# A change to a kernel

A Trainium2 kernel in raw Bass. Each change is traced through the code before it is run; then its result is given, and at the end why.

## The inputs

From the reference program:

~~~python
D_MODEL = 1024
BATCH = 1
SEQ = 256
DEPTH = 2
PL_DIM = 256
N_EVEN = (DEPTH + 1) // 2
N_ODD = DEPTH // 2
CONV_A_WIDTH = D_MODEL
CONV_A_KERNEL = 3
GDN_HEADS = 8
GDN_HEAD_DIM = 128
GDN_WIDTH = GDN_HEADS * GDN_HEAD_DIM
GDN_CONV_KERNEL = 4
GDN_CHUNK = 64
HGRN_HEAD_DIM = 128
HGRN_WIDTH = 2 * D_MODEL
HGRN_HEADS = HGRN_WIDTH // HGRN_HEAD_DIM
HGRN_CHUNK = 32
EVEN_IN = 4 * CONV_A_WIDTH + 4 * GDN_WIDTH + 2 * GDN_HEADS
EVEN_MIX = CONV_A_WIDTH + GDN_WIDTH
ODD_IN = 4 * HGRN_WIDTH
ODD_MIX = HGRN_WIDTH
DEEPNORM_ALPHA = (2.0 * DEPTH) ** 0.25
DEEPNORM_BETA = (8.0 * DEPTH) ** -0.25
NORM_EPS = 1e-5
DEPTH_2 = 1
N_MIXERS = 3
RMS_EPS = 1e-6
BLOCK = 128
NEG = -1e30
SWA_HEAD_DIM = 64
SWA_HEADS = D_MODEL // SWA_HEAD_DIM
SWA_KV_HEADS = SWA_HEADS // 8
SWA_GROUP = SWA_HEADS // SWA_KV_HEADS
WINDOW = 128
SB_HEAD_DIM = 64
SB_HEADS = D_MODEL // SB_HEAD_DIM
RET_QK_DIM = 256
RET_HEADS = D_MODEL // RET_QK_DIM
RET_V_DIM = 2 * RET_QK_DIM
D_FF = 4 * D_MODEL
def setup_inputs(seed=0):
    out = dict(first_inputs(seed))
    for name, value in second_inputs(seed + 1).items():
        if name != "x":
            out[name + "_2"] = value
    return out
def setup_inputs(seed=0):
    import zlib
    import numpy as np
    out = dict(_drawn_inputs(seed))
    spreads = {}
    factors = {'gdn_norm_g': 8.0,
     'lower_bounds': 8.0,
     'hgrn_norm_g': 8.0,
     'attn_norm_2': 6.432,
     'mlp_norm_2': 9.416,
     'final_norm_2': 8.113,
     'swa_sinks_2': 8.0}
    for name, (base, spread) in spreads.items():
        noise = np.random.default_rng([zlib.crc32(name.encode()), seed]).standard_normal(out[name].shape)
        drawn = base * np.exp(spread * noise) if base else spread * noise
        out[name] = __import__('jax').numpy.asarray(drawn.astype(out[name].dtype))
    for name, factor in factors.items():
        out[name] = (out[name] * factor).astype(out[name].dtype)
    return out
~~~

## The kernel

This version passes the check below. Parts that the changes do not touch are left out, as marked.

~~~python
from contextlib import ExitStack
import concourse.bass as bass
from concourse import mybir
F32 = mybir.dt.float32
F32R = mybir.dt.float32r
I32 = mybir.dt.int32
ALU = mybir.AluOpType
ACT = mybir.ActivationFunctionType
AX_X = mybir.AxisListType.X
P = 128
T = 256
NT = T // P
D = 1024
KT = D // P
COLS = 512
RAWK = 4
SPLK = 2
NRAW = 6
NSPL = 6
# ... lines 20 to 25 left out
EPS = 1e-5
# ... lines 27 to 40 left out
GD_COLUMNS = {"gd_q": 0, "gd_k": 1, "gd_v": 2, "gd_z": 3}
HG_PARTS = ("hg_f", "hg_q", "hg_v", "hg_z")
HG_COLUMNS = {"hg_q": 0, "hg_f": 1, "hg_v": 2, "hg_z": 3}
SKEW = 10
# ... lines 45 to 49 left out
def load_list():
    def chunks(name, first, n):
        return [(name, first + i, 0, half) for i in range(n) for half in range(2)]
    def out_projection(name):
        first = [(name, c, 0, half) for c in range(2) for half in range(2)]
# ... lines 55 to 66 left out
FIRST_SPLIT = {}
# ... lines 68 to 96 left out
Q_SPREAD = 128.0
# ... lines 98 to 103 left out
OUT = ("out_even", "out_odd")
def part_count(layer, first, second):
    return 4 * layer + 2 * first + second + 1
def build(nc, a, consts, out):
    with ExitStack() as ctx:
        def sem(name):
            return ctx.enter_context(nc.semaphore(name))
        def sb(name, shape, dt=F32, stack=ctx):
            return stack.enter_context(nc.sbuf_tensor(name, shape, dt))
# ... lines 113 to 119 left out
        xtok = sb("xtok", [P, NT, D])
# ... lines 121 to 134 left out
        after = con[:, C_AFTER:C_AFTER + P]
# ... lines 136 to 138 left out
        pick = {s: con[:, C_PICK + 192 * i:C_PICK + 192 * (i + 1)].bitcast(I32) for i, s in enumerate((1, 4, 16))}
        pick_half = con[:, C_PICK + 3 * 192:C_DIST].bitcast(I32)
        ndist = con[:, C_DIST:C_DIST + 3 * P]
        with ExitStack() as ph:
# ... lines 143 to 151 left out
            gt = sb("gt", [P, 9, NT, GH], stack=ph)
            kn = sb("kn", [P, 4, NT, GH], stack=ph)
# ... lines 154 to 177 left out
        zt = sb("zt", [P, NT, D])
        gb = sb("gb", [P, 2, D])
        eg = sb("eg", [P, 2, COLS])
        xf = sb("xf", [P, 2, 2 * T])
        ptk = sb("ptk", [P, NT, T])
        p_hi = sb("p_hi", [P, NT, T], F32R)
# ... lines 184 to 189 stand in the diff
            ka = sb("ka", [P, 2, T], stack=ph)
            va = sb("va", [P, 2, P], stack=ph)
            dg = sb("dg", [P, 2, 4 * P], stack=ph)
            rsum = sb("rsum", [P, 2, 4], stack=ph)
            sink_row = sb("sink_row", [P, AH], stack=ph)
            nsink = sb("nsink", [P, AH], stack=ph)
# ... lines 196 to 198 left out
        def act_tiles(c):
            hi, lo, b = ((ya_hi, ya_lo, 0), (yb_hi, yb_lo, 8))[c // 2] if c < 4 else (ac_hi, ac_lo, 16)
            return hi[:, 4 * c - b:4 * c - b + 4, :], lo[:, 4 * c - b:4 * c - b + 4, :]
        DB = [[ctx.enter_context(nc.psum_tensor(f"dense{i}{j}", [P, 512], F32)) for j in range(2)] for i in range(2)]
        low_banks = ctx.enter_context(nc.psum_tensor("bank01", [P, 1024], F32))
        SB = [low_banks[:, 0:512], low_banks[:, 512:1024]]
# ... lines 205 to 209 left out
        split_used = sem("split_used")
# ... lines 211 to 218 left out
        norm_rows = sem("norm_rows")
        p_loaded = sem("p_loaded")
        stored = sem("stored")
# ... lines 222 to 267 left out
        mean_done = sem("mean_done")
        rstd_done = sem("rstd_done")
# ... lines 270 to 309 left out
        att_pt = sem("att_pt")
        att_scale = sem("att_scale")
        att_root = sem("att_root")
        att_o = sem("att_o")
        att_hi = sem("att_hi")
        att_ready = sem("att_ready")
# ... lines 316 to 321 stand in the diff
            return DB[PAIR[(name, i)]]
        def unit_slot(u):
            return raw[:, u % NRAW, :]
        def weights(c, part):
            name, i, g, half = c
            k0 = (g * KT + half * RAWK + part * SPLK) * P
            def rows(w, n=SPLK):
# ... lines 329 to 331 left out
            if name in GD_COLUMNS:
                first = (4 + GD_COLUMNS[name]) * D + i * 2 * P
                return wide(a["w_in_even"][0][:, first:first + 2 * P])
            if name == "hcbz":
                return rows(a["w_in_even"][0][:, 0:4 * D]).rearrange("p k (s c) -> p k s c", s=4)[:, :, :, i * P:(i + 1) * P]
            if name in HG_COLUMNS:
                first = HG_COLUMNS[name] * 2 * D + i * 2 * P
                return wide(a["w_in_odd"][0][:, first:first + 2 * P])
            if name == "pl":
                return a["w_pl"][i][part * P:(part + 1) * P, :].rearrange("(k p) c -> p k c", p=P)
            tensor, layer, col = {"out_even": ("w_out_even", 0, i), "out_odd": ("w_out_odd", 0, i), "gate": ("w_pl_gate", i // 2, i % 2),
                                  "q_att": ("swa_w_qkv_2", 0, i), "o_att": ("swa_w_o_2", 0, i),
                                  "up": ("mlp_w_up_2", 0, i), "down": ("mlp_w_down_2", 0, i)}[name]
            w = a[tensor][layer]
            return rows(w[:, col * COLS:(col + 1) * COLS])
# ... lines 347 to 357 left out
        def _(sp):
            def load_x(c):
                cols = slice(c * COLS, (c + 1) * COLS)
                for i in range(NT):
                    sp.dma_start(xtok[:, i, cols], a["x"][0, i * P:(i + 1) * P, cols]).then_inc(x_loaded[c], 16)
            load_x(0)
            for u in range(SPLITS):
# ... lines 365 to 367 left out
                if u == NRAW:
                    for row, name in ((CONV_A, "conv_a_w"), (LB, "lower_bounds"), (LNG, "ln_g"), (LNB, "ln_b"), (ATTN, "attn_norm_2"),
# ... lines 370 to 372 left out
                        sp.dma_start(GAF[row:row + src.shape[0], 1, 0:P], src).then_inc(stacks_loaded, 16)
                if u >= NRAW:
                    sp.wait_ge(lo_done, u - NRAW + 1)
                dst = raw[:, slot, :]
                if c[0] == "kv_att":
                    k0 = (c[3] * RAWK + part * SPLK) * P
                    w = a["swa_w_qkv_2"][0][k0:k0 + SPLK * P, AH * AD:AH * AD + 2 * P]
                    w = w.rearrange("(k p) c -> p k c", p=P)
                    d = dst.rearrange("p (k c) -> p k c", k=SPLK)
                    for j in range(4):
                        sp.dma_start(d[:, :, j * AD:(j + 1) * AD], w[:, :, (j // 2) * AD:(j // 2 + 1) * AD]).then_inc(raw_ready[slot], 16)
                    for r in range(2):
                        sp.dma_start(d[:, :, (2 + r) * P:(3 + r) * P], w[:, :, P:2 * P]).then_inc(raw_ready[slot], 16)
                elif c[0] == "hcbz":
                    d, w = dst.rearrange("p (k s c) -> p k s c", k=SPLK, s=4), weights(c, part)
                    for k in range(SPLK):
                        sp.dma_start(d[:, k], w[:, k]).then_inc(raw_ready[slot], 16)
# ... lines 390 to 398 stand in the diff
                pool.wait_ge(att_root, t + 1)
                if t - 1 > 0:
                    pool.wait_ge(att_t, t - 1)
                pool.tensor_tensor(dg[:, t % 2, :].rearrange("p (u c) -> p u c", u=4), ident.unsqueeze(1).broadcast_to([P, 4, P]),
                                   rsum[:, t % 2, :].unsqueeze(2).broadcast_to([P, 4, P]), ALU.mult).then_inc(att_scale, 1)
            for u in range(SPLITS):
                pool.wait_ge(hi_done, u + 1)
                if u >= NSPL:
                    pool.wait_ge(split_used, u - NSPL + 1)
                slot, half = u % NSPL, SPLK * COLS // 2
                first = half if u < FIRST_SPLIT[("up", 0, 0)] else 0
                if first:
                    pool.tensor_tensor(wlo[:, slot, 0:half], unit_slot(u)[:, 0:half], whi[:, slot, 0:half].bitcast(F32), ALU.subtract)
                pool.tensor_tensor(wlo[:, slot, first:2 * half], unit_slot(u)[:, first:2 * half], whi[:, slot, first:2 * half].bitcast(F32),
                                   ALU.subtract).then_inc(lo_done, 1)
                beside = u - FIRST_SPLIT[("q_att", 1, 0)] - AHEAD
                if 1 <= beside < 3:
                    scales(beside - 1)
# ... lines 417 to 422 stand in the diff
            def group_start(name, i):
                if BEFORE[(name, i)] > 0:
                    pe.wait_ge(pair_free[PAIR[(name, i)]], BEFORE[(name, i)])
            def three(out_, lw, rw, start, stop, l_cols=None):
                (lh, ll), (rh, rl_) = lw, rw
                pe.matmul(out_, lh, rh, start=start, stop=False, skip_group_check=True)
                pe.matmul(out_, lh, rl_, start=False, stop=False, skip_group_check=True)
                return pe.matmul(out_, ll, rh, start=False, stop=stop, skip_group_check=True)
            def unit_ready(u=None):
                if u is None:
                    u = at["unit"]
                    at["unit"] += 1
                pe.wait_ge(lo_done, u + 1)
                slot = u % NSPL
                return (whi[:, slot, :].rearrange("p (k c) -> p k c", k=SPLK), wlo[:, slot, :].rearrange("p (k c) -> p k c", k=SPLK))
            def feature_unit(name, i, q, xh, xl, tiles=4):
                if q == 0:
                    group_start(name, i)
                wh, wl = unit_ready()
                bank = pair_of(name, i)
                for kk in range(SPLK):
                    k = q * SPLK + kk
                    for t in range(tiles):
                        cols = slice(t * P, (t + 1) * P)
                        last = three(bank[t // 2][:, (t % 2) * T:(t % 2 + 1) * T], (wh[:, kk, cols], wl[:, kk, cols]),
                                     (xh[:, k, :], xl[:, k, :]), start=(k == 0 and t % 2 == 0), stop=(k == KT - 1))
                return last
            def token_unit(name, i, q, xh, xl, start, stop):
                wh, wl = unit_ready()
                bank = pair_of(name, i)
                for kk in range(SPLK):
                    k = q * SPLK + kk
                    for t in range(NT):
                        tok = slice(t * P, (t + 1) * P)
                        last = three(bank[t][:, :], (xh[:, k, tok], xl[:, k, tok]), (wh[:, kk, :], wl[:, kk, :]),
                                     start=start and kk == 0, stop=stop and kk == SPLK - 1)
                return last
            def dense_feature(name, i, q, xh, xl):
                feature_unit(name, i, q, xh, xl).then_inc(split_used, 1)
            def transposes(name, first, src, source_ready, counts, halves=range(2)):
                for c in halves:
                    pe.wait_ge(source_ready, counts[c])
                    group_start(name, first + c)
                    bank = pair_of(name, first + c)
# ... lines 467 to 472 left out
            def token_half(u, bank, t, q, xh, xl, start, stop):
                wh, wl = unit_ready(u)
                tok = slice(t * P, (t + 1) * P)
# ... lines 476 to 493 left out
            def layer_tail(layer):
                first = at["unit"] - SKEW
                at["unit"] = FIRST_SPLIT[("gate", 2 * layer, 0)] + 8
                for t in range(NT):
                    for n in range(SKEW, 16):
# ... lines 499 to 502 left out
                        if t == 1:
                            last.then_inc(split_used, 1)
# ... lines 505 to 511 left out
                for k in range(2):
                    wh, wl = unit_ready(first + 16 + k)
                    for t in range(NT):
                        tok = slice(t * P, (t + 1) * P)
                        for c in range(2):
                            cols = slice(c * COLS, (c + 1) * COLS)
                            w = [x[:, :, :].rearrange("p k c -> p (k c)")[:, cols] for x in (wh, wl)]
                            last = three(SB[2 * t + c][:, :], (p_hi[:, k, tok], p_lo[:, k, tok]), w, start=(k == 0), stop=(k == 1))
                    last.then_inc(split_used, 1)
                for c in range(2):
                    for t in range(NT):
                        for q in range(4):
                            pe.wait_ge(ln_ready, part_count(layer, t, q // 2))
                            last = token_half(first + 18 + 4 * c + q, pair_of(OUT[layer], c)[t], t, q, ya_hi, ya_lo, q == 0, q == 3)
                            if t == 1:
                                last.then_inc(split_used, 1)
# ... lines 528 to 557 left out
            def wide_unit(half, bank, xh, xl, tokens_out=False, u=None):
# ... lines 559 to 562 left out
                wh, wl = [w[:, u % NSPL, :].rearrange("p (k c) -> p k c", k=4) for w in (whi, wlo)]
                for kk in range(4):
                    k = 4 * half + kk
                    for j in range(2):
                        cols = slice(j * P, (j + 1) * P)
# ... lines 568 to 573 left out
            def gd_dense(n):
# ... lines 575 to 580 left out
                wide_unit(half, pair_of(group, p)[1 if part in ("gd_q", "gd_z") else 0], x_hi, x_lo).then_inc(split_used, 1)
# ... lines 582 to 593 left out
            def unit(g_buf, u):
# ... lines 595 to 597 left out
            def gdn(half, s):
                for g in range(2):
# ... lines 600 to 602 left out
                    tok = slice(g * P, (g + 1) * P)
# ... lines 604 to 671 left out
            def out_unit(name, n):
# ... lines 673 to 681 left out
                token_unit(name, c, q, xh, xl, g == 0 and q == 0, g == 1 and q == 3).then_inc(split_used, 1)
# ... lines 683 to 707 left out
            def hg_dense(g):
# ... lines 709 to 717 left out
                if g == 1:
                    last.then_inc(split_used, 2)
                elif g != 2:
                    last.then_inc(split_used, 1)
# ... lines 722 to 796 left out
            pe.wait_ge(rstd_done, 1)
# ... lines 798 to 800 left out
            for q in range(4):
                wh, wl = unit_ready()
                for kk in range(SPLK):
                    k = q * SPLK + kk
                    for t in range(2):
                        cols = slice(t * P, (t + 1) * P)
# ... lines 807 to 810 left out
                last.then_inc(split_used, 1)
            def o_unit(c, q):
# ... lines 813 to 815 left out
                token_unit("o_att", c, q, ya_hi, ya_lo, q == 0, q == 3).then_inc(split_used, 1)
            dense_feature("q_att", 1, 0, x_hi, x_lo)
            for t in range(11):
# ... lines 819 to 848 left out
                if t >= 3:
# ... lines 850 to 853 left out
                    v = slice((r // 4) * AD, (r // 4 + 1) * AD)
                    for j in range(2):
                        part = slice(j * AD, (j + 1) * AD)
# ... lines 857 to 861 left out
            for c, q in ((1, 1), (0, 2), (0, 3), (1, 2), (1, 3)):
                o_unit(c, q)
                if (c, q) == (1, 2):
                    transposes("mlp_t", 0, xtok, r_done, [2], range(1))
            for c in range(8):
                for q in range(4):
                    if c == 0:
                        pe.wait_ge(x_ready, 4 + q + 1)
                    dense_feature("up", c, q, x_hi, x_lo)
                    if c == 0 and q == 0:
                        transposes("mlp_t", 0, xtok, r_done, [2, 4], range(1, 2))
# ... lines 873 to 894 stand in the diff
            raised = {}
            at = {"unit": 0}
            def link(ins, sem_=act_chain):
                ins.then_inc(sem_, 1)
                settle(sem_)
            def settle(sem_):
                raised[id(sem_)] = raised.get(id(sem_), 0) + 1
                act.wait_ge(sem_, raised[id(sem_)])
            def tables(name):
                if at.get("tables") != name:
                    at["tables"] = name
                    act.preload_act_table_set(name)
            def split_until(end):
                while at["unit"] < min(end, SPLITS):
                    u = at["unit"]
                    act.wait_ge(raw_ready[u % NRAW], ready_at[u])
                    if u >= NSPL:
                        act.wait_ge(split_used, u - NSPL + 1)
                        act.wait_ge(lo_done, u - NSPL + 1)
                    act.activation(whi[:, u % NSPL, :], unit_slot(u), ACT.Copy).then_inc(hi_done, 1)
                    at["unit"] += 1
            def group_ready(name, i):
                if (name, i) in UNITS_DONE:
                    act.wait_ge(split_used, UNITS_DONE[(name, i)])
                else:
                    act.wait_ge(turned, TURNED[(name, i)])
            def take_hi(src, hi, base, parts=range(4)):
                for b in parts:
                    act.wait_ge(xf_done, base + b + 1)
                    act.activation(hi[:, 2 * b:2 * b + 2, :], src[:, b % 2, :].rearrange("p (k t) -> p k t", k=2), ACT.Copy).then_inc(xhi_done, 1)
                    settle(xhi_done)
            def take_p(layer):
                act.wait_ge(p_t, layer + 1)
                act.activation(p_hi[:, :, :], SB[0][:, :].rearrange("p (k t) -> p k t", k=2), ACT.Copy).then_inc(p_hi_done, 1)
                settle(p_hi_done)
            def load_rows(layer):
                act.dma_start(ptk[:, :, :], a["p"][layer, 0].rearrange("(t p) c -> p t c", p=P)).then_inc(p_loaded, 16)
                act.dma_start(gb[:, 0, :], a["ln_g"][layer:layer + 1, :].broadcast_to([P, D])).then_inc(norm_rows, 16)
                act.dma_start(gb[:, 1, :], a["ln_b"][layer:layer + 1, :].broadcast_to([P, D])).then_inc(norm_rows, 16)
            def rstd(n, eps):
                tables(LOG_TABLES)
                act.wait_ge(mean_done, n + 1)
                link(act.activation(mv[:, :, 2:3], mv[:, :, 1:2], ACT.Ln, bias=eps))
                act.activation(mv[:, :, 2:3], mv[:, :, 2:3], ACT.Exp, scale=-0.5).then_inc(rstd_done, 1)
                settle(rstd_done)
            act.dma_start(con[:, 0:C_NEG], consts[:, 0:C_NEG]).then_inc(consts_loaded, 16)
            act.dma_start(tail_w[:, :, :], a["w_in_even"][0][:, 8 * D:8 * D + 16].rearrange("(k p) c -> p k c", p=P)).then_inc(tail_loaded, 16)
# ... lines 942 to 950 left out
            act.activation(tail_hi[:, :, :], tail_w[:, :, :], ACT.Copy).then_inc(tail_split, 1)
            settle(tail_split)
            def gates():
                act.wait_ge(tail_turned, 1)
                act.activation(gt[:, 0:2, :, :].rearrange("p s t h -> p t s h"),
                    SB[1][:, T:T + 32].rearrange("p (t s h) -> p t s h", t=2, s=2), ACT.Copy).then_inc(tail_copied, 1)
# ... lines 957 to 968 left out
            def conv_taps(p, part):
# ... lines 970 to 976 left out
                for i in range(2):
                    w = 3 * 24 + GD_COLUMNS["gd_" + part] * GH + 2 * p + i
                    cols = slice(i * T, (i + 1) * T)
                    act.activation(cv[:, si, cols], bank[:, cols], ACT.Identity, scale=colA[:, w:w + 1]).then_inc(conv_tap, 1)
# ... lines 981 to 995 left out
            def key_norms(half):
# ... lines 997 to 1000 left out
                act.activation(kn[:, 3, :, hh], kn[:, 1, :, hh], ACT.Exp, scale=-1.0).then_inc(k_norms, 1)
                settle(k_norms)
            def gdn(half, s):
                for g in range(2):
# ... lines 1005 to 1014 left out
                    if s == 18:
                        act.wait_ge(gdn_vector, dve_step(half, 17, 0))
                        hh = 4 * half + 2 * g
                        link(act.activation(B[:, :].rearrange("p (h t) -> p h t", h=2), qT[:, hh:hh + 2, :], ACT.Square,
                                            scale=(EPS * P * Q_SPREAD) ** 0.5))
# ... lines 1020 to 1023 left out
                    if s == 20:
                        act.wait_ge(gdn_products, pe_step(half, 20, g))
                        link(act.activation(B[:, :], B[:, :], ACT.Ln, scale=1.0 / P, bias=EPS * Q_SPREAD * 1e-6))
                        act.activation(B[:, :], B[:, :], ACT.Exp, scale=-0.5).then_inc(gdn_rstd, 1)
                        settle(gdn_rstd)
                if s == 20:
                    for g in range(2):
                        act.wait_ge(gdn_vector, dve_step(half, 20, g))
                        hh = 4 * half + 2 * g
                        act.activation(yb_hi[:, hh:hh + 2, :], VB[:, g, :].rearrange("p (h t) -> p h t", h=2), ACT.Copy).then_inc(gdn_hi, 1)
                        settle(gdn_hi)
            def ya(j):
# ... lines 1036 to 1039 left out
                act.activation(hs[:, :], bank[0][:, 0:T], ACT.Copy).then_inc(h_copied, 1)
# ... lines 1041 to 1043 left out
            def ya_first(j):
# ... lines 1045 to 1048 left out
                act.activation(yf[:, :], pair_of("hcbz", j)[0][:, T:2 * T], ACT.Identity, scale=colB[:, w:w + 1]).then_inc(ya_tap, 1)
                settle(ya_tap)
            def ya_high(j):
                act.wait_ge(ya_done, j + 1)
                act.activation(ya_hi[:, j, :], pair_of("hcbz", j)[1][:, 0:T], ACT.Copy).then_inc(ya_hi_done, 1)
                settle(ya_hi_done)
            for n in range(GD_STEPS):
# ... lines 1056 to 1073 left out
                if n == 4:
                    act.wait_ge(tail_out, 1)
                    act.activation(hs[0:16, :], SB[1][0:16, 0:T], ACT.Copy).then_inc(tail_rows, 1)
# ... lines 1077 to 1108 left out
            def tile_rstd(layer, t):
                act.wait_ge(ln_mean, 2 * layer + t + 1)
                link(act.activation(mv[:, t, 2:3], mv[:, t, 1:2], ACT.Ln, bias=EPS))
                act.activation(mv[:, t, 2:3], mv[:, t, 2:3], ACT.Exp, scale=-0.5).then_inc(ln_rstd, 1)
                settle(ln_rstd)
            def ln_high(layer, t):
                for c in range(2):
                    act.wait_ge(ln_turned, part_count(layer, t, c))
                    act.activation(ya_hi[:, 4 * c:4 * c + 4, t * P:(t + 1) * P], pair_of(OUT[layer], c)[t][:, :].rearrange("p (k t) -> p k t", k=4),
                        ACT.Copy).then_inc(ln_hi, 1)
                    settle(ln_hi)
            def gate_at(layer, c, t):
# ... lines 1121 to 1123 left out
                else:
                    act.wait_ge(split_used, FIRST_SPLIT[("gate", 2 * layer + c, 0)] + 4)
                if 4 * layer + n - 1 > 0:
                    act.wait_ge(x2_done, 4 * layer + n - 1)
                act.activation(eg[:, n % 2, :], pair_of(OUT[layer], c)[t][:, :], ACT.Tanh, scale=0.5).then_inc(gate_tanh, 1)
                settle(gate_tanh)
            def x2_high(layer, c, t):
                act.wait_ge(x2_turned, part_count(layer, c, t))
                bank, tok = pair_of(OUT[layer], c)[t], slice(t * P, (t + 1) * P)
                if layer == 0:
                    act.activation(x_hi[:, 4 * c:4 * c + 4, tok], bank[:, :].rearrange("p (k t) -> p k t", k=4), ACT.Copy).then_inc(x2_hi, 1)
# ... lines 1135 to 1140 left out
            def layer_end(layer):
                first = FIRST_SPLIT[(OUT[layer], 0, 0)]
# ... lines 1143 to 1168 left out
            def hg_forget(p):
# ... lines 1170 to 1174 left out
                for i in range(2):
                    h, cols = 2 * p + i, slice(i * T, (i + 1) * T)
                    act.activation(bank[:, cols], fth[:, cols], ACT.Identity, scale=lbc[:, 5, h:h + 1], bias=lbc[:, 4, h:h + 1]).then_inc(hg_decay, 1)
                    settle(hg_decay)
                for i in range(2):
                    h, cols = 2 * p + i, slice(i * T, (i + 1) * T)
# ... lines 1181 to 1185 left out
            def hg_move(p, n):
# ... lines 1187 to 1190 left out
                act.activation(ranked(p, n + 1)[:, :, :, 0:s], hw[:, n % 2, :].rearrange("p (m b c) -> p m b c", b=2, c=8 * s)[:, :, :, 0:s],
                               ACT.Copy).then_inc(hg_moved, 1)
                settle(hg_moved)
            def hg_value(p):
# ... lines 1195 to 1197 left out
                act.activation(vtok[:, p % 2, :], pair_of("vz", p)[0][:, :], ACT.Copy).then_inc(hg_v, 1)
# ... lines 1199 to 1212 left out
            def hg_root(p):
# ... lines 1214 to 1216 left out
                act.activation(SB[3][:, :], SB[3][:, :], ACT.Exp, scale=-0.5).then_inc(hg_rs, 1)
                settle(hg_rs)
                tables(SILU_TABLES)
            def hg_high(p):
                act.wait_ge(hg_y, p + 1)
                hi = (ya_hi, yb_hi)[p // 4]
                act.activation(hi[:, 2 * (p % 4):2 * (p % 4) + 2, :], SB[3][:, :].rearrange("p (h t) -> p h t", h=2), ACT.Copy).then_inc(hg_hi, 1)
# ... lines 1224 to 1254 left out
            act.dma_start(gb[:, 0, :], a["final_norm_2"].rearrange("(o n) -> o n", o=1).broadcast_to([P, D])).then_inc(norm_rows, 16)
            split_until(FIRST_SPLIT[("q_att", 1, 0)] + AHEAD)
            for t in range(11):
# ... lines 1258 to 1270 left out
                if 2 <= t < 10:
# ... lines 1272 to 1274 left out
                    link(act.activation(pt[:, t % 2, 0:4 * P], SB[2][:, :], ACT.Copy))
                    act.activation(pt[:, t % 2, 4 * P:6 * P], SB[3][:, 0:2 * P], ACT.Copy).then_inc(att_pt, 1)
                    settle(att_pt)
                if t >= 3:
                    act.wait_ge(att_o, t - 2)
                    act.activation(ya_hi[:, t - 3, :], SB[(t - 3) % 2][:, 0:T], ACT.Copy).then_inc(att_hi, 1)
# ... lines 1281 to 1284 left out
            for c in range(8):
                split_until(FIRST_SPLIT[("up", c, 0)] + 4 + AHEAD)
                bank = pair_of("up", c)
                for b in range(2):
                    act.wait_ge(relu_done, 2 * c + b + 1)
                    link(act.activation(bank[b][:, :], bank[b][:, :], ACT.Square))
                    act.activation(act_tiles(c)[0][:, 2 * b:2 * b + 2, :], bank[b][:, :].rearrange("p (k t) -> p k t", k=2), ACT.Copy).then_inc(a_hi_done, 1)
                    settle(a_hi_done)
            split_until(SPLITS)
            for i in range(NT):
                act.wait_ge(mean_done, 3 + i)
# ... lines 1296 to 1305 stand in the diff
            raised = {}
            def link(ins, sem_=vec_chain):
                ins.then_inc(sem_, 1)
                settle(sem_)
            def settle(sem_):
                raised[id(sem_)] = raised.get(id(sem_), 0) + 1
                vec.wait_ge(sem_, raised[id(sem_)])
            def group_ready(name, i):
                if (name, i) in UNITS_DONE:
                    vec.wait_ge(split_used, UNITS_DONE[(name, i)])
                else:
                    vec.wait_ge(turned, TURNED[(name, i)])
            def free(name, i):
                vec.sem_inc(pair_free[PAIR[(name, i)]], 1)
            def take(name, first, src, hi, lo, base, gain=None, offset=None, parts=range(4)):
# ... lines 1321 to 1325 left out
                for b in parts:
                    c, half = b // 2, b % 2
                    if half == 0:
                        group_ready(name, first + c)
                    bank = pair_of(name, first + c)[half]
# ... lines 1331 to 1333 left out
                    else:
                        for j in range(2):
# ... lines 1336 to 1340 left out
                            else:
                                link(vec.tensor_scalar(o, i_, colB[:, gain + k:gain + k + 1], colB[:, offset + k:offset + k + 1],
                                    ALU.mult, ALU.add), sig)
                    if half == 1:
                        free(name, first + c)
                    if b > parts[0]:
                        low(b - 1)
                low(parts[-1])
            take("x_t", 0, xf0, x_hi, x_lo, 0, parts=range(2))
            take("x_t", 0, xf0, x_hi, x_lo, 0, parts=range(2, 4))
# ... lines 1351 to 1356 left out
            def gates():
# ... lines 1358 to 1367 left out
                vec.scalar_tensor_tensor(gt[:, 5, :, :], gt[:, 5, :, :], -1.0,
                    gate_rows[:, 0, :].unsqueeze(1).broadcast_to([P, NT, GH]), ALU.mult, ALU.mult).then_inc(gates_ready, 1)
# ... lines 1370 to 1417 left out
            def gdn(half, s):
                for g in range(2):
# ... lines 1420 to 1449 left out
                    elif s < 16:
# ... lines 1451 to 1460 left out
                        else:
                            o = columns(XT[:, g, :], lv, 1) if s == 15 else columns(XN[:, g, :], lv, 0)
                            vec.tensor_tensor(o, B[:, 0:256].rearrange("p (n r) -> p n r", r=lv), o, ALU.add).then_inc(gdn_vector, 1)
# ... lines 1464 to 1556 left out
            def part_stats(c, i):
                link(vec.bn_stats(stats[:, i, c, :], xtok[:, i, c * COLS:(c + 1) * COLS]))
            def residual(name, alpha, turn=None):
                for c in range(2):
                    group_ready(name, c)
                    bank = pair_of(name, c)
                    for i in range(NT):
                        o = xtok[:, i, c * COLS:(c + 1) * COLS]
                        vec.scalar_tensor_tensor(o, o, alpha, bank[i][:, :], ALU.mult, ALU.add).then_inc(r_done, 1)
# ... lines 1566 to 1571 left out
            def row_stats(squares):
                for i in range(NT):
                    link(vec.bn_aggr(mv[:, i, 0:2], stats[:, i, :, :].rearrange("p c s -> p (c s)")), mean_done if i and not squares else vec_chain)
                if squares:
                    link(vec.tensor_tensor(mv[:, :, 3:4], mv[:, :, 0:1], mv[:, :, 0:1], ALU.mult))
                    vec.tensor_tensor(mv[:, :, 1:2], mv[:, :, 1:2], mv[:, :, 3:4], ALU.add).then_inc(mean_done, 1)
                    settle(mean_done)
            def out_residual(layer, t):
                for c in range(2):
                    if t == 0:
                        vec.wait_ge(out_half, 2 * layer + c + 1)
                    else:
                        vec.wait_ge(split_used, FIRST_SPLIT[(OUT[layer], 0, 0)] + 14 + 2 * c)
                    bank, cols = pair_of(OUT[layer], c)[t], slice(c * COLS, (c + 1) * COLS)
# ... lines 1586 to 1588 left out
            def ln_gain(layer, t):
                vec.wait_ge(norm_rows, 32 * (layer + 1))
                for c in range(2):
                    bank, cols = pair_of(OUT[layer], c)[t], slice(c * COLS, (c + 1) * COLS)
                    link(vec.scalar_tensor_tensor(bank[:, :], bank[:, :], mv[:, t, 0:1], gb[:, 0, cols], ALU.subtract, ALU.mult))
            def ln_offset(layer, t):
                vec.wait_ge(ln_rstd, 2 * layer + t + 1)
                for c in range(2):
                    bank, cols = pair_of(OUT[layer], c)[t], slice(c * COLS, (c + 1) * COLS)
                    link(vec.scalar_tensor_tensor(xtok[:, t, cols], bank[:, :], mv[:, t, 2:3], gb[:, 1, cols], ALU.mult, ALU.add), ln_done)
            def ln_low(layer, t):
                for c in range(2):
                    vec.wait_ge(ln_hi, part_count(layer, t, c))
                    four_, tok = slice(4 * c, 4 * c + 4), slice(t * P, (t + 1) * P)
                    vec.tensor_tensor(ya_lo[:, four_, tok], pair_of(OUT[layer], c)[t][:, :].rearrange("p (k t) -> p k t", k=4),
                        ya_hi[:, four_, tok].bitcast(F32), ALU.subtract).then_inc(ln_ready, 1)
                    settle(ln_ready)
            def gated(layer, c, t):
                n = 2 * c + t
                vec.wait_ge(gate_tanh, 4 * layer + n + 1)
                vec.wait_ge(split_used, FIRST_SPLIT[("pl", layer, 0)] + 2)
# ... lines 1610 to 1614 left out
            def x2_low(layer, c, t):
                vec.wait_ge(x2_hi, part_count(layer, c, t))
                bank, tok = pair_of(OUT[layer], c)[t], slice(t * P, (t + 1) * P)
# ... lines 1618 to 1679 left out
            def hg_blocks(p, n):
                s, par = 4 ** n, p % 2
                f = decays(p, s).rearrange("p (m b t) -> p m b t", b=2, t=4)
                three = hw[:, n % 2, :].rearrange("p (m b c) -> p m b c", b=2, c=8 * s)[:, :, :, s:4 * s]
# ... lines 1684 to 1721 left out
            for g in range(HG_STEPS):
# ... lines 1723 to 1738 left out
                for p in range(HH // 2):
# ... lines 1740 to 1748 left out
                    if r == 17:
                        vec.wait_ge(hg_hi, p + 1)
                        hi, lo = ((ya_hi, ya_lo), (yb_hi, yb_lo))[p // 4]
                        tiles = slice(2 * (p % 4), 2 * (p % 4) + 2)
# ... lines 1753 to 1776 left out
            vec.tensor_scalar(va[:, 1, :], bank[1][:, P:2 * P], mv[:, 1, 2:3], None, ALU.mult).then_inc(att_in, 1)
# ... lines 1778 to 1781 left out
            def scores(t):
# ... lines 1783 to 1787 left out
                for j in range(2):
                    link(vec.scalar_tensor_tensor(lg[:, t % 3, 3 * j * P:3 * (j + 1) * P], ndist, 2.0 ** (-8.0 * (2 * t + j + 1) / AH),
                        bank[j][:, 0:3 * P], ALU.mult, ALU.add))
# ... lines 1791 to 1797 left out
                vec.tensor_tensor(ex, two[0], ng, ALU.add).then_inc(att_neg, 1)
                settle(att_neg)
            def scales(t):
                par = t % 2
                vec.wait_ge(att_exp, t + 1)
                link(vec.tensor_tensor(st_att[:, par, 3, :], st_att[:, par, 3, :], st_att[:, par, 2, :], ALU.add))
# ... lines 1804 to 1819 left out
            residual("o_att", 1.0, turn=lambda c: take("mlp_t", 0, xf, x_hi, x_lo, 4, MLPN, parts=range(2 * c, 2 * c + 2)))
            row_stats(True)
            take_root_row(2)
            for c in range(8):
                group_ready("up", c)
                bank = pair_of("up", c)
                for b in range(2):
                    tiles = bank[b][:, :].rearrange("p (k t) -> p k t", k=2)
                    vec.scalar_tensor_tensor(tiles, tiles, 0.0, root[:, :].unsqueeze(1).broadcast_to([P, 2, T]), ALU.max, ALU.mult).then_inc(relu_done, 1)
                    settle(relu_done)
                hi, lo = act_tiles(c)
                for b in range(2):
                    vec.wait_ge(a_hi_done, 2 * c + b + 1)
                    two = slice(2 * b, 2 * b + 2)
                    vec.tensor_tensor(lo[:, two, :], bank[b][:, :].rearrange("p (k t) -> p k t", k=2), hi[:, two, :].bitcast(F32),
# ... lines 1835 to 1857 stand in the diff
    out = np.zeros((P, C_ALL), np.float32)
    out[:, C_ID:C_ID + P] = i == j
    out[:, C_UPTO:C_UPTO + P] = i <= j
    out[:, C_AFTER:C_AFTER + P] = i > j
    out[:, C_ONES:C_ONES + P] = 1
    for n, s in enumerate(LEVELS):
# ... lines 1864 to 1867 left out
    for n, s in enumerate((1, 4, 16)):
# ... lines 1869 to 1882 left out
def kernel(**inputs):
# ... lines 1884 to 1896 left out
    out = nc.dram_tensor("out_0_dram", (1, T, D), F32, kind="ExternalOutput").ap()
# ... lines 1898 to 1900 left out
~~~

## The check

Each version is built for the chip and then run in the instruction-level simulator with its race detector on. The run must end, and the outputs must be finite and agree with the reference within bounds. A version can fail by a data race, a semaphore race, a deadlock, NaN or inf, wrong values, a read of memory that it has not written, or a refusal by the build. The simulator fills memory that was never written with NaN and refuses most reads of bytes that still belong to an earlier tile.

## Change 1, to the kernel above

~~~diff
--- before.py
+++ after.py
@@ -184,6 +184,7 @@
         p_lo = sb("p_lo", [P, NT, T], F32R)
         stats = sb("stats", [P, NT, 2, 6])
         mv = sb("mv", [P, NT, 4])
+        half_stats = sb("half_stats", [P, 4, 6])
         root = sb("root", [P, T])
         with ExitStack() as ph:
             qa = sb("qa", [P, KT, T], stack=ph)
@@ -316,6 +317,9 @@
         relu_done = sem("relu_done")
         a_hi_done = sem("a_hi_done")
         a_ready = sem("a_ready")
+        down_part = sem("down_part")
+        end_sum = sem("end_sum")
+        end_gain = sem("end_gain")
         final_done = sem("final_done")
         vec_chain, act_chain = sem("vec_chain"), sem("act_chain")
         def pair_of(name, i):
@@ -390,9 +394,12 @@
                 else:
                     w = weights(c, part)
                     sp.dma_start(dst.rearrange("p (k c) -> p k c", k=w.shape[1]), w).then_inc(raw_ready[slot], 16)
-            for i in range(NT):
-                sp.wait_ge(final_done, 2 * i + 1)
-                sp.dma_start(out[0, i * P:(i + 1) * P, 0:COLS], zt[:, i, 0:COLS]).then_inc(stored, 16)
+            for c in range(2):
+                cols = slice(c * COLS, (c + 1) * COLS)
+                sp.wait_ge(final_done, c + 1)
+                sp.dma_start(out[0, 0:P, cols], zt[:, 0, cols]).then_inc(stored, 16)
+            sp.wait_ge(final_done, 3)
+            sp.dma_start(out[0, P:T, COLS:D], zt[:, 1, COLS:D]).then_inc(stored, 16)
         @block.gpsimd
         def _(pool):
             def scales(t):
@@ -417,6 +424,10 @@
                 if beside == 3:
                     for t in range(2, 8):
                         scales(t)
+            pool.wait_ge(norm_rows, 80)
+            for n, cols in enumerate((slice(0, COLS), slice(COLS, COLS + T), slice(COLS + T, D))):
+                pool.wait_ge(end_sum, n + 1)
+                pool.tensor_tensor(zt[:, 1, cols], xtok[:, 1, cols], gb[:, 0, cols], ALU.mult).then_inc(end_gain, 1)
         @block.tensor
         def _(pe):
             at = {"unit": 0}
@@ -873,22 +884,44 @@
                 if c == 0:
                     pe.wait_ge(rstd_done, 2)
                     root_row()
-            for g in range(4):
-                for c in range(2):
-                    if g == 0:
-                        group_start("down", c)
-                    for q in range(4):
-                        ch = (8 * g + 2 * q) // 4
-                        pe.wait_ge(a_ready, 2 * ch + q % 2 + 1)
-                        ah, al = act_tiles(ch)
-                        wh, wl = unit_ready()
-                        bank = pair_of("down", c)
-                        for kk in range(SPLK):
-                            for t in range(NT):
-                                tok = slice(t * P, (t + 1) * P)
-                                k = 2 * (q % 2) + kk
-                                last = three(bank[t][:, :], (ah[:, k, tok], al[:, k, tok]), (wh[:, kk, :], wl[:, kk, :]),
-                                             start=(g == 0 and q == 0 and kk == 0), stop=(g == 3 and q == 3 and kk == 1))
+            def down_unit(u, c, chunk, tiles, last=False):
+                ch = chunk // 2
+                pe.wait_ge(a_ready, chunk + 1)
+                ah, al = act_tiles(ch)
+                wh, wl = unit_ready(u)
+                for kk in range(SPLK):
+                    k = 2 * (chunk % 2) + kk
+                    for t in tiles:
+                        tok = slice(t * P, (t + 1) * P)
+                        done = three(pair_of("down", c)[t][:, :], (ah[:, k, tok], al[:, k, tok]), (wh[:, kk, :], wl[:, kk, :]),
+                                     start=(chunk == 0 and kk == 0), stop=(last and kk == 1))
+                return done
+            DOWN_SKEW = 6
+            for n in range(32 - DOWN_SKEW):
+                g, c, q = n // 8, n // 4 % 2, n % 4
+                if n in (0, 4):
+                    group_start("down", c)
+                down_unit(None, c, 4 * g + q, range(NT), n == 27).then_inc(split_used, 1)
+            first = at["unit"]
+            for t in range(NT):
+                for n in range(32 - DOWN_SKEW, 32):
+                    c, q = n // 4 % 2, n % 4
+                    u = first + n - (32 - DOWN_SKEW)
+                    if t == 1 and n == 31:
+                        ah, al = act_tiles(7)
+                        wh, wl = unit_ready(u)
+                        for b in range(2):
+                            cols, tok = slice(b * T, (b + 1) * T), slice(P, T)
+                            for kk in range(SPLK):
+                                k = 2 + kk
+                                last = three(pair_of("down", 1)[1][:, cols], (ah[:, k, tok], al[:, k, tok]), (wh[:, kk, cols], wl[:, kk, cols]),
+                                             start=False, stop=(kk == 1))
+                            last.then_inc(down_part, 1)
+                        continue
+                    last = down_unit(u, c, 12 + q, [t], q == 3)
+                    if q == 3:
+                        last.then_inc(down_part, 1)
+                    elif t == 1:
                         last.then_inc(split_used, 1)
         @block.scalar
         def _(act):
@@ -1296,10 +1329,9 @@
                 link(act.activation(mv[:, i, 2:3], mv[:, i, 1:2], ACT.Ln, bias=RMS_EPS))
                 act.activation(mv[:, i, 2:3], mv[:, i, 2:3], ACT.Exp, scale=-0.5).then_inc(rstd_done, 1)
                 settle(rstd_done)
-            act.wait_ge(final_done, 2)
-            act.dma_start(out[0, 0:P, COLS:D], zt[:, 0, COLS:D]).then_inc(stored, 16)
-            act.wait_ge(final_done, 4)
-            act.dma_start(out[0, P:T, COLS:D], zt[:, 1, COLS:D]).then_inc(stored, 16)
+            act.wait_ge(end_gain, 1)
+            link(act.activation(zt[:, 1, 0:COLS], zt[:, 1, 0:COLS], ACT.Copy, scale=mv[:, 1, 2:3]))
+            act.dma_start(out[0, P:T, 0:COLS], zt[:, 1, 0:COLS]).then_inc(stored, 16)
             act.wait_ge(stored, 64)
         @block.vector
         def _(vec):
@@ -1835,23 +1867,37 @@
                         ALU.subtract).then_inc(a_ready, 1)
                     settle(a_ready)
                 free("up", c)
+            def end_square(i, parts):
+                link(vec.bn_aggr(mv[:, i, 0:2], parts.rearrange("p c s -> p (c s)")))
+                vec.scalar_tensor_tensor(mv[:, i, 1:2], mv[:, i, 0:1], mv[:, i, 0:1], mv[:, i, 1:2], ALU.mult, ALU.add).then_inc(mean_done, 1)
+                settle(mean_done)
             for c in range(2):
-                group_ready("down", c)
-                for i in range(NT):
-                    o = xtok[:, i, c * COLS:(c + 1) * COLS]
-                    link(vec.tensor_tensor(o, o, pair_of("down", c)[i][:, :], ALU.add))
-                    part_stats(c, i)
-                    if c == 1:
-                        link(vec.bn_aggr(mv[:, i, 0:2], stats[:, i, :, :].rearrange("p c s -> p (c s)")))
-                        vec.scalar_tensor_tensor(mv[:, i, 1:2], mv[:, i, 0:1], mv[:, i, 0:1], mv[:, i, 1:2], ALU.mult, ALU.add).then_inc(mean_done, 1)
-                        settle(mean_done)
+                vec.wait_ge(down_part, c + 1)
+                o = xtok[:, 0, c * COLS:(c + 1) * COLS]
+                link(vec.tensor_tensor(o, o, pair_of("down", c)[0][:, :], ALU.add))
+                part_stats(c, 0)
+            end_square(0, stats[:, 0, :, :])
             vec.wait_ge(norm_rows, 80)
-            for i in range(NT):
-                vec.wait_ge(rstd_done, 3 + i)
-                for c in range(2):
-                    cols = slice(c * COLS, (c + 1) * COLS)
-                    vec.scalar_tensor_tensor(zt[:, i, cols], xtok[:, i, cols], mv[:, i, 2:3], gb[:, 0, cols], ALU.mult, ALU.mult).then_inc(final_done, 1)
-                    settle(final_done)
+            vec.wait_ge(rstd_done, 3)
+            for c in range(2):
+                cols = slice(c * COLS, (c + 1) * COLS)
+                vec.scalar_tensor_tensor(zt[:, 0, cols], xtok[:, 0, cols], mv[:, 0, 2:3], gb[:, 0, cols], ALU.mult, ALU.mult).then_inc(final_done, 1)
+                settle(final_done)
+            vec.wait_ge(down_part, 3)
+            o = xtok[:, 1, 0:COLS]
+            link(vec.tensor_tensor(o, o, pair_of("down", 0)[1][:, :], ALU.add), end_sum)
+            for b in range(2):
+                link(vec.bn_stats(half_stats[:, b, :], xtok[:, 1, b * T:(b + 1) * T]))
+            for b in range(2):
+                vec.wait_ge(down_part, 4 + b)
+                cols = slice(COLS + b * T, COLS + (b + 1) * T)
+                link(vec.tensor_tensor(xtok[:, 1, cols], xtok[:, 1, cols], pair_of("down", 1)[1][:, b * T:(b + 1) * T], ALU.add), end_sum)
+                link(vec.bn_stats(half_stats[:, 2 + b, :], xtok[:, 1, cols]))
+            end_square(1, half_stats[:, :, :])
+            vec.wait_ge(rstd_done, 4)
+            vec.wait_ge(end_gain, 3)
+            vec.tensor_scalar(zt[:, 1, COLS:D], zt[:, 1, COLS:D], mv[:, 1, 2:3], None, ALU.mult).then_inc(final_done, 1)
+            settle(final_done)
 def shape_constants():
     import numpy as np
     i, j = np.arange(P)[:, None], np.arange(P)[None, :]
~~~

### Trace

1. The hunks in order.
   - SBUF: adds `half_stats` [P,4,6].
   - Semaphores: adds `down_part`, `end_sum`, `end_gain`.
   - SP: stores row tile 0 (both halves) and tile 1 columns 512:1024, on `final_done` 1, 2, 3.
   - Pool: after its split loop, three products into `zt[:, 1, cols]`, waiting on `norm_rows` and `end_sum`, raising `end_gain`.
   - PE: 26 down units on both row tiles, then the last 6 once per tile, the very last in two column halves; `down_part` is raised.
   - ACT: scales and stores `zt[:, 1, 0:COLS]`.
   - DVE: new tail with `end_square`, `half_stats` and per-part sums.

2. `half_stats` costs 4·6·4 = 96 bytes per partition, so a space sum is skipped. Its writers are `bn_stats` into rows 0, 1 (`b`), then 2, 3 (`2 + b`). All four are written and linked before `end_square(1, half_stats[:, :, :])`. Each covers 256 elements, so equal-weight aggregation of 24 values per partition matches the old two 512-element parts.

3. Stores: `stored` gets 2 + 1 from SP and 1 from ACT, 4·16 = 64, matching `act.wait_ge(stored, 64)`. The regions are tile 0 at 0:512 and 512:1024, tile 1 at 512:1024 (SP) and 0:512 (ACT). All four quarters are covered once. `final_done` is raised twice for tile 0 and once for tile 1, each settled, so 1, 2, 3 have single meanings.

4. Does the new unit order read the right weights and tiles? For n = 0..25, g = n // 8, c = n // 4 % 2, q = n % 4 is the old nest flattened. Old `ch = (8g+2q)//4 = 2g + q//2`; new `chunk // 2` with chunk = 4g+q gives the same. The wait `chunk + 1` equals the old `2*ch + q%2 + 1`. `start` is true only for chunk 0, kk 0, at n = 0 and n = 4, and `group_start` runs at exactly those two. The argument `n == 27` is never true within 26 trips, so no early stop. Then n = 26, 27 are c = 0, q = 2, 3 and n = 28..31 are c = 1, q = 0..3, chunk 12+q. Unit `first + n - 26` follows in sequence. The split-out last unit uses `act_tiles(7)` and k = 2, 3, which is chunk 15; its `a_ready` 16 was met on the t = 0 trip.

5. Is `split_used` short? After the 26 units it stands, with all earlier units, at SPLITS − 6. In the t = 1 pass it rises for n = 26, 28, 29, 30 only: two fewer than before. The greediest printed waiter is `act.wait_ge(split_used, u - NSPL + 1)` at u = SPLITS − 1, which asks SPLITS − 6; Pool asks the same. `group_ready("down", c)`, the waiter for the full count, is removed. Six retained units fill the six slots and nothing overwrites them. No deadlock here.

6. `down_part` values: n = 27 at t = 0 gives 1 (pair c = 0, bank 0); n = 31 at t = 0 gives 2 (c = 1, bank 0); n = 27 at t = 1 gives 3 (c = 0, bank 1); then 4 and 5 for the two column halves of c = 1, bank 1. All come from PE matmuls; the Trainium skill's TensorE page states that matmuls complete in program order, so each value has one meaning. DVE waits 1, 2, 3, 4, 5 in the same order.

7. Which bank does PE write while DVE reads, at each value?
   - After 1: DVE reads (0, bank 0), PE writes (1, bank 0). Different.
   - After 2: DVE reads (1, bank 0), PE writes (0, bank 1). Different.
   - After 3: DVE reads (0, bank 1), PE writes (1, bank 1). Different.
   - After 4: DVE runs `pair_of("down", 1)[1][:, b * T:(b + 1) * T]` with b = 0, columns 0:256 of (1, bank 1). PE goes straight on to b = 1: `three(pair_of("down", 1)[1][:, cols], ...)` with columns 256:512 of the same tensor.
   `DB` tensors are [P, 512] F32, 2 KiB per partition: one bank exactly. Both accesses span all 128 partitions, so all quadrants.

8. Does anything order the b = 1 matmuls against that DVE read? Between `last.then_inc(down_part, 1)` for b = 0 and the b = 1 matmuls there is no PE wait; the six matmuls follow at once. DVE waits only for 4, while their completion is 5. The bytes are disjoint, but the Trainium skill's page on PSUM says a TensorE write and a VectorE read on one bank and quadrant collide even at disjoint columns, with no arbitration, and asks for guarding by bank rather than by address.

9. Could timing separate them anyway? Between values 3 and 4 PE does 18 matmuls of 512 columns and six of 256. DVE has one 512 add and two 256 `bn_stats` in that span, so it plausibly waits at 4. Value 4 then releases DVE while six more matmuls of 256 columns are under way in that bank. Overlap is the expected case, and is the evident aim of the split. A purely byte-based detector would see no overlap; the printed lines do not settle that, but the check counts a bank conflict.

10. Accumulation in the halves: `start=False` in both, and bits were set by chunk 0 over the 512 columns, so the half writes add. No wrong sum absent the collision.

11. Pool tail: `xtok`, `gb` and `zt` are all SBUF, legal for GpSimd. `norm_rows` 80 is five loads of 16 (two per layer and the final one). `end_sum` 1, 2, 3 match columns 0:512, 512:768, 768:1024, raised by linked DVE adds. Pool then only reads `xtok`, as does DVE's `bn_stats`.

12. `zt[:, 1]` readers: ACT waits `end_gain` 1 and has settled its own `rstd_done` 4 before scaling 0:512; `link` orders its store. DVE waits `rstd_done` 4 and `end_gain` 3 before 512:1024. Regions are disjoint. ACT `Copy` with a [P,1] scale: the skill lets scale be a per-partition pointer; Copy's special operand handling is named but not detailed, leaving a small doubt about H.

13. `mean_done` still rises once per tile, meeting ACT's 3 and 4; `mv[:, 0]` and `mv[:, 1]` are separate columns.

14. Weighing: counts, slots, stores and values all close. The one uncovered access is DVE reading columns 0:256 of the second down pair's bank 1 while PE writes columns 256:512 of it, with no wait between. The forecast is a PSUM bank conflict there, with the detector's granularity as the main doubt.

Verdict before the run: it fails with a data race (chance of passing: 41 in 100).

### Result

The version failed with a data race.

~~~text
PsumBankConflict: PSUM bank conflict (core 0): DVE READ(dense11) and the earlier PE WRITE(dense11) both use PSUM bank 3, partitions 0-31, and nothing orders them: the earlier instruction is PE instruction #6212 and engine DVE is only synchronized with PE instructions through #6206.
Prior Instruction I-8651 :  PE Matmult out=[dt.float32@dense11_set+256:[[512, 128], [1, 256]]] in=[dt.float32r@whi_set+5888:[[6144, 128], [1, 256]], dt.float32r@ac_lo_set+3968:[[4096, 128], [1, 128]]] start_tensor_calc=False stop_tensor_calc=True tile_size=(128, 128) tile_position=(0, 0)  update:S[down_part]++1
Current Instruction I-13101 : DVE TensorTensor wait:S[down_part]>=4 out=[dt.float32@xtok_set+1536:[[2048, 128], [1, 256]]] in=[dt.float32@xtok_set+1536:[[2048, 128], [1, 256]], dt.float32@dense11_set:[[512, 128], [1, 256]]] op=AluOpType.add  update:S[end_sum]++1
~~~

## Trying a fix

Steps 7 and 8 found it: PE #6212 (I-8651) is the last `b = 1` matmul, at `dense11_set+256`; I-13101 reads `dense11` after `down_part` 4, which covers PE only through #6206. The read needs count 5, since both halves share bank 3.

~~~diff
--- before.py
+++ after.py
@@ -1890,5 +1890,5 @@
                 link(vec.bn_stats(half_stats[:, b, :], xtok[:, 1, b * T:(b + 1) * T]))
             for b in range(2):
-                vec.wait_ge(down_part, 4 + b)
+                vec.wait_ge(down_part, 5)
                 cols = slice(COLS + b * T, COLS + (b + 1) * T)
                 link(vec.tensor_tensor(xtok[:, 1, cols], xtok[:, 1, cols], pair_of("down", 1)[1][:, b * T:(b + 1) * T], ALU.add), end_sum)
~~~

Count 5 comes from #6212, the last PE write to `dense11`, so both DVE reads follow every write to that bank. PE raises `down_part` exactly five times and waits on nothing from this DVE tail, so no deadlock arises. The tile skew, the half statistics and the Pool products stay. The risk is a fault hidden behind this one, chiefly Pool writing `zt[:, 1, cols]` or ACT scaling it; their printed waits appear complete. Chance of passing: 86 in 100.

The patched version passed the check.

The run confirms that both reads after `down_part` 5 pass the check; the patched version was not run on a chip. This cures the fault, because count 5 follows the last PE write to `dense11`. It gives up the overlap of DVE's first half-add with the `b = 1` matmuls. Value 4 now has no waiter, so the column split of the last unit's matmuls releases nothing early. The tile skew, Pool products and half statistics stay.

## Why change 1 failed

The deciding rule is in the Trainium skill's PSUM page: a TensorE write and a VectorE access to one bank and quadrant must be ordered, even on disjoint columns.

Before the change, `group_ready("down", c)` stood ahead of DVE's reads of each pair, and by its name it waited for all of that group's units, though the table behind it is left out.

On a chip, the harm comes where the accesses overlap: that page records `PSUM_COLLISION` and wrong read data for a TensorE write against a VectorE read. That overlap was not run on hardware.

The trace in hindsight. Steps 7 and 8 decided it, and they hold: step 7 names the two accesses and their shared bank, and step 8 the missing wait.

Step 9's count also holds: 18 matmuls of 512 columns (three units of six) and six of 256 lie between values 3 and 4. Its overlap claim was an estimate of timing, and the check did not need it.

Step 9's doubt about a byte-based detector is settled: the checker guards by bank and partition group. Step 12's doubt about a `Copy` with a [P,1] scale is settled for the build and simulator, since the patched version keeps that line and passes.

Step 5's premise that `split_used` stands at SPLITS − 6 after the 26 units rests on left-out lines.

To carry over. When a matmul group's output is split by columns so that VectorE can start on the first part, check that the next part goes to another PSUM bank, or that semaphores order the read against each TensorE write to the same bank and quadrant: the read waits for the write, or the write waits for the read. Disjoint columns of one bank do not suffice.
